# A change to a kernel

A Trainium2 kernel in raw Bass. Each change is traced through the code before it is run; then its result is given, and at the end why.

## The inputs

From the reference program:

~~~python
D_MODEL = 1024
BATCH = 1
SEQ = 1024
DEPTH = 1
NORM_EPS = 1e-6
RWKV_HEAD = 64
RWKV_HEADS = 8
RWKV_DIM = RWKV_HEADS * RWKV_HEAD
DECAY_LORA = 64
ICLR_LORA = 64
GATE_LORA = 160
GN_EPS = 64e-5
MLA_HEADS = 8
Q_LORA = 256
KV_LORA = 128
NOPE_DIM = 64
ROPE_DIM = 32
V_DIM = 64
ROPE_THETA = 10000.0
Q_BLOCK = 128
D_FF = 4 * D_MODEL
RWKV_SIZES = (RWKV_DIM, RWKV_DIM, RWKV_DIM, DECAY_LORA, ICLR_LORA, GATE_LORA)
RWKV_COLS = 3 * RWKV_DIM + DECAY_LORA + ICLR_LORA + GATE_LORA
IN_SIZES = (RWKV_COLS, Q_LORA, KV_LORA, ROPE_DIM, D_MODEL, D_MODEL)
IN_COLS = RWKV_COLS + Q_LORA + KV_LORA + ROPE_DIM + 2 * D_MODEL
kernel_name = 'hybrid_rwkv7_mla_gated_block'
_drawn_inputs = setup_inputs
def setup_inputs(seed: int = 0) -> dict:
    key = jax.random.key(seed)
    ks = jax.random.split(key, 32)
    f32 = jnp.float32
    L = DEPTH
    def nrm(k, shape, scale):
        return jax.random.normal(k, shape, f32) * scale
    def gain(k, shape):
        return 1.0 + 0.05 * jax.random.normal(k, shape, f32)
    return {
        'x': jax.random.normal(ks[0], (BATCH, SEQ, D_MODEL), f32),
        'positions': jnp.broadcast_to(jnp.arange(SEQ, dtype=jnp.int32)[None, :], (BATCH, SEQ)),
        'norm_mix': gain(ks[1], (L, D_MODEL)),
        'w_in': nrm(ks[2], (L, D_MODEL, IN_COLS), D_MODEL ** -0.5),
        'mu_shift': jax.random.uniform(ks[3], (L, RWKV_COLS), f32, 0.0, 1.0),
        'w0': jax.random.uniform(ks[4], (L, RWKV_DIM), f32, -6.0, 1.0),
        'w_up': nrm(ks[5], (L, DECAY_LORA, RWKV_DIM), 0.5 * DECAY_LORA ** -0.5),
        'a0': nrm(ks[6], (L, RWKV_DIM), 0.5),
        'a_up': nrm(ks[7], (L, ICLR_LORA, RWKV_DIM), 0.5 * ICLR_LORA ** -0.5),
        'g_up': nrm(ks[8], (L, GATE_LORA, RWKV_DIM), GATE_LORA ** -0.5),
        'k_k': 0.85 + 0.05 * jax.random.normal(ks[9], (L, RWKV_DIM), f32),
        'k_a': gain(ks[10], (L, RWKV_DIM)),
        'r_k': nrm(ks[11], (L, RWKV_HEADS, RWKV_HEAD), 0.1),
        'ln_w': gain(ks[12], (L, RWKV_DIM)),
        'ln_b': nrm(ks[13], (L, RWKV_DIM), 0.02),
        'w_o_rwkv': nrm(ks[14], (L, RWKV_DIM, D_MODEL), RWKV_DIM ** -0.5),
        'q_norm': gain(ks[15], (L, Q_LORA)),
        'w_uq': nrm(ks[16], (L, Q_LORA, MLA_HEADS * (NOPE_DIM + ROPE_DIM)), Q_LORA ** -0.5),
        'kv_norm': gain(ks[17], (L, KV_LORA)),
        'w_ukv': nrm(ks[18], (L, KV_LORA, MLA_HEADS * (NOPE_DIM + V_DIM)), KV_LORA ** -0.5),
        'w_o_mla': nrm(ks[19], (L, MLA_HEADS * V_DIM, D_MODEL), (MLA_HEADS * V_DIM) ** -0.5),
        'w_out': nrm(ks[20], (L, D_MODEL, D_MODEL), D_MODEL ** -0.5),
        'norm_ffn': gain(ks[21], (L, D_MODEL)),
        'w_ff_up': nrm(ks[22], (L, D_MODEL, D_FF), D_MODEL ** -0.5),
        'w_ff_down': nrm(ks[23], (L, D_FF, D_MODEL), D_FF ** -0.5),
        'norm_final': gain(ks[24], (D_MODEL,)),
    }
def setup_inputs(seed=0):
    import zlib
    import numpy as np
    out = dict(_drawn_inputs(seed))
    spreads = {}
    factors = {'w_up': 7.22,
     'k_k': 29.616,
     'k_a': 3.076,
     'ln_w': 17.054,
     'ln_b': 40.959,
     'q_norm': 8.0,
     'kv_norm': 8.0,
     'norm_ffn': 3.563,
     'r_k': 3.512}
    for name, (base, spread) in spreads.items():
        noise = np.random.default_rng([zlib.crc32(name.encode()), seed]).standard_normal(out[name].shape)
        drawn = base * np.exp(spread * noise) if base else spread * noise
        out[name] = jnp.asarray(drawn.astype(out[name].dtype))
    for name, factor in factors.items():
        out[name] = (out[name] * factor).astype(out[name].dtype)
    return out
~~~

## The kernel

This version passes the check below. Parts that the changes do not touch are left out, as marked.

~~~python
import numpy as np
import concourse.bass as bass
from concourse import mybir
from contextlib import ExitStack
F32, F32R, I32 = mybir.dt.float32, mybir.dt.float32r, mybir.dt.int32
ALU = mybir.AluOpType
ACT = mybir.ActivationFunctionType
AXX = mybir.AxisListType.X
P = 128
T, D, FF = 1024, 1024, 4096
NT, KD, NF = T // P, D // P, FF // P
HALF = 512
# ... lines 13 to 26 left out
NG = FF // (2 * P)
# ... lines 28 to 108 left out
UP_AT = {wp: n for n, wp in enumerate(UP_ORDER)}
# ... lines 110 to 112 left out
for _n, _wp in enumerate(UP_ORDER):
# ... lines 114 to 119 left out
ADDED = {cg: n + 1 for n, cg in enumerate(add_order())}
# ... lines 121 to 137 left out
def program(nc, a, out):
# ... lines 139 to 151 left out
    with ctx:
# ... lines 153 to 265 left out
        x_hi = (hT[1][:, 4:6, t0], hT[0][:, 4:6, t1])
        x_lo = (hT[1][:, 6:8, t0], hT[0][:, 6:8, t1])
        y_hi = (yh0[:], hT[1][:, 4:6, t1])
        y_lo = (yl0[:], hT[1][:, 6:8, t1])
        ylast = place(11, ("ylast_hi", [P, NG, HALF], F32R), ("ylast_lo", [P, NG, HALF], F32R))
        xlast = [x[:, 0:4, t1] for x in hT]
        wsm, = place(119, ("wsm", [P, HALF], F32))
        z_raw = [place(at, (f"z_raw{n}", [P, 2, HALF], F32))[0] for n, at in enumerate((107, 111, 119, 123))]
# ... lines 274 to 287 left out
        ps = [ctx.enter_context(nc.psum_tensor(f"bank{i}", [P, 512], F32)) for i in range(8)]
# ... lines 289 to 328 left out
        s_pe0 = sem("pT_first_evacuated")
        s_pe1 = sem("pT_second_evacuated")
        s_pv = sem("pv_done")
# ... lines 332 to 443 left out
        s_dh, s_dl = Again(s_pe0, 64), Again(s_pv, 32)
# ... lines 445 to 473 left out
        with nc.Block() as block:
            @block.sync
            def _(sp):
# ... lines 477 to 495 left out
                def store_chunk(w):
# ... lines 497 to 504 left out
                    elif n == NRC - 1:
                        sp.wait_ge(s_zl, 2)
                        for q in range(TAIL_STORES):
                            for m, src in enumerate((zhigh[q * TW:(q + 1) * TW, w % 2, 1:TQ + 1], zlow[q * TW:(q + 1) * TW, 0:TQ])):
# ... lines 509 to 620 left out
                for r, m in enumerate((0, 0, 1)):
# ... lines 622 to 676 left out
                def load_step(s):
# ... lines 678 to 680 left out
                    if s >= 2:
                        sp.wait_ge(*s_dl(down_splits(s - 3) + 2))
# ... lines 683 to 690 left out
                    if src_a is not None:
                        if two_sums and s % NS >= 4:
                            sp.wait_ge(*s_dl(down_splits(s - 2)))
# ... lines 694 to 744 left out
            def _(pool):
# ... lines 746 to 765 left out
                for w, sign in enumerate((-1.0, 1.0)):
# ... lines 767 to 795 left out
                for r in (0, CH):
                    for w, kind in enumerate((1, 0, 1)):
# ... lines 798 to 875 left out
            def _(act):
# ... lines 877 to 976 left out
                for n, (kind, g, j) in enumerate(OUTS):
# ... lines 978 to 1148 left out
                def tat_evac(i):
                    act.wait_ge(s_tam, i + 1)
                    for m, src in enumerate((ps[4][:, 0:256], ps[6][:, 256:512])):
# ... lines 1152 to 1353 left out
                def round_step(s):
# ... lines 1355 to 1363 left out
                    if q == len(DOWN) - 1:
                        nc.scalar.activation(x_hi[b][:, :, 0:3 * P], x_raw[b][:, :, 0:3 * P], ACT.Copy).then_inc(s_dh.sem, 1)
                        nc.scalar.activation(xlast[0][:, g // 4, (g % 4) * P:(g % 4 + 2) * P].rearrange("p (g t) -> p g t", t=P),
                                             x_raw[b][:, :, 3 * P:HALF], ACT.Copy).then_inc(s_dh.sem, 1)
                        return
                    nc.scalar.activation(x_hi[b], x_raw[b], ACT.Copy).then_inc(s_dh.sem, 1)
                    if DOWN[q][3] is not None:
                        act.wait_ge(*s_ys(down_sums(s)))
                    nc.scalar.activation(y_hi[b], yb_raw[b], ACT.Copy).then_inc(s_dh.sem, 1)
                def round_last(s):
                    g = 2 * (s % NS)
                    act.wait_ge(*s_ys(down_sums(s)))
                    nc.scalar.activation(ylast[0][:, g:g + 2, :], z_raw[s % 4][:], ACT.Copy).then_inc(s_dh.sem, 1)
# ... lines 1377 to 1451 left out
            def _(dve):
# ... lines 1453 to 1571 left out
                for n, (kind, g, j) in enumerate(OUTS):
# ... lines 1573 to 2070 left out
                def rest_step(s):
# ... lines 2072 to 2078 left out
                    dve.wait_ge(*s_dh(n + 1))
                    if q == len(DOWN) - 1:
                        g = 2 * (s % NS)
                        nc.vector.tensor_tensor(x_lo[b][:, :, 0:3 * P], x_raw[b][:, :, 0:3 * P], x_hi[b][:, :, 0:3 * P].bitcast(F32),
                                                ALU.subtract).then_inc(s_dl.sem, 1)
                        dve.wait_ge(*s_dh(n + 2))
                        hi, lo = [x[:, g // 4, (g % 4) * P:(g % 4 + 2) * P].rearrange("p (g t) -> p g t", t=P) for x in xlast]
                        nc.vector.tensor_tensor(lo, x_raw[b][:, :, 3 * P:HALF], hi.bitcast(F32), ALU.subtract).then_inc(s_dl.sem, 1)
                    else:
                        nc.vector.tensor_tensor(x_lo[b], x_raw[b], x_hi[b].bitcast(F32), ALU.subtract).then_inc(s_dl.sem, 1)
                        dve.wait_ge(*s_dh(n + 2))
                        nc.vector.tensor_tensor(y_lo[b], yb_raw[b], y_hi[b].bitcast(F32), ALU.subtract).then_inc(s_dl.sem, 1)
                def sum_last(s):
                    b = s % 2
                    dve.wait_ge(*s_dl(down_splits(s - 1) + 2))
                    dve.wait_ge(*s_ld[b](16 * down_loads(s)))
                    nc.vector.tensor_tensor(z_raw[s % 4][:], yb_raw[b], z_raw[s % 4][:], ALU.add).then_inc(s_ys.sem, 1)
                def rest_last(s):
                    g = 2 * (s % NS)
                    dve.wait_ge(*s_dh(down_splits(s + 2)))
                    nc.vector.tensor_tensor(ylast[1][:, g:g + 2, :], z_raw[s % 4][:], ylast[0][:, g:g + 2, :].bitcast(F32),
                                            ALU.subtract).then_inc(s_dl.sem, 1)
# ... lines 2101 to 2219 left out
            def _(pe):
# ... lines 2221 to 2235 left out
                def project_c(i, k0=0, k1=KD):
# ... lines 2237 to 2239 left out
                    for k in range(k0, k1):
# ... lines 2241 to 2243 left out
                        for m, (st, mv) in enumerate(((uT[0], wc_hi), (uT[1], wc_hi), (uT[0], wc_lo))):
                            ins = nc.tensor.matmul(ps[4 + i % 2][:, 0:CC], st[:, k, tok], mv[:, k, :],
# ... lines 2246 to 2268 left out
                def first_gate(g):
                    pe.wait_ge(s_wcl, KD + 1)
                    for k in range(KD):
                        for m, (st, mv) in enumerate(((ew_hi, uT[0]), (ew_lo, uT[0]), (ew_hi, uT[1]))):
                            ins = nc.tensor.matmul(ps[6 + g][:], st[:, k, :], mv[:, k, g * HALF:(g + 1) * HALF],
# ... lines 2274 to 2282 left out
                def project(n):
# ... lines 2284 to 2293 left out
                    if kind == "v":
                        tok = slice(j * P, (j + 1) * P)
                        terms = [(st[:, 2, tok], mv[:, 1, :]) for st, mv in ((cT[0], ukv_hi), (cT[1], ukv_hi), (cT[0], ukv_lo))]
                    elif kind == "k":
                        pe.wait_ge(s_ul, 3)
                        terms = [(st[:, 0, j * P:(j + 1) * P], mv[:, 2, g * HALF:(g + 1) * HALF])
                                 for st, mv in ((ukv_hi, cT[0]), (ukv_lo, cT[0]), (ukv_hi, cT[1]))]
                    else:
                        pe.wait_ge(s_ul, 2)
                        col = {"x": 2 * j * P, "rot": (2 * j + 1) * P, "q": (4 + j) * P}[kind]
                        terms = [(st[:, k, col:col + P], mv[:, k, g * HALF:(g + 1) * HALF]) for k in range(2)
                                 for st, mv in ((uq_hi, cT[0]), (uq_lo, cT[0]), (uq_hi, cT[1]))]
                    for m, (st, mv) in enumerate(terms):
                        ins = nc.tensor.matmul(bank[:], st, mv, start=(m == 0), stop=(m == len(terms) - 1))
# ... lines 2308 to 2374 left out
                def fill(bank, g, j0, j1):
                    for j in range(j0, j1):
                        k = j // 3
                        st, mv = ((fw_hi, uT[0]), (fw_lo, uT[0]), (fw_hi, uT[1]))[j % 3]
                        ins = nc.tensor.matmul(ps[bank][:], st[:, k, :], mv[:, k, g * HALF:(g + 1) * HALF],
# ... lines 2380 to 2425 left out
                def half_chunk(w, g):
# ... lines 2427 to 2437 left out
                    for k in range(KD):
                        for m, (st, mv) in enumerate(((w_hi, uT[0]), (w_lo, uT[0]), (w_hi, uT[1]))):
                            ins = nc.tensor.matmul(ps[2 * slot + g][:], st[:, slot, k, :], mv[:, k, g * HALF:(g + 1) * HALF],
# ... lines 2441 to 2519 left out
                tiles = ((0, 0), (1, 1), (0, 1), (1, 0))
                def naturals(i, c):
# ... lines 2522 to 2526 left out
                    for w, src in enumerate((ar[:, c, 0, tok], bT[:, c, tok], zk[:, c, tok], vT[:, i, c, :])):
                        ins = nc.tensor.transpose(ps[0][:, w * P:(w + 1) * P], src, ident[:])
                    ins.then_inc(s_tn, 1)
                def products(i, hs):
# ... lines 2531 to 2533 left out
                    for q in range(2):
                        c = 2 * hs + q
                        for h, m in tiles:
# ... lines 2537 to 2539 left out
                        for h, m in tiles:
# ... lines 2541 to 2568 left out
                def solve_a(i):
# ... lines 2570 to 2573 left out
                    for c in range(RC):
                        for m, h in tiles:
# ... lines 2576 to 2709 left out
                def branch(b, g, w, first=None):
                    src, sl = (yin, oin)[w], slice(g * HALF, (g + 1) * HALF)
                    for k in range(RC):
                        if first is not None:
                            pe.wait_ge(s_ctl, 6 + RC * first + k + 1)
                        for m, (st, mv_) in enumerate(((wo_hi, src[0]), (wo_lo, src[0]), (wo_hi, src[1]))):
                            ins = nc.tensor.matmul(ps[4 * b + 2 * g + w][:], st[:, b, w, k, :], mv_[:, k, sl],
# ... lines 2717 to 2755 left out
                def out_slice(n, k, parts=(0, 1, 2)):
                    i, sl = n // 2, slice((n % 2) * HALF, (n % 2 + 1) * HALF)
                    for m in parts:
                        st, mv_ = ((mg[0], wout_hi), (mg[1], wout_hi), (mg[0], wout_lo))[m]
                        ins = nc.tensor.matmul(ps[n % 4][:], st[:, k, i * P:(i + 1) * P], mv_[k][:, sl],
                                               start=(k == 0 and m == 0), stop=(k == KD - 1 and m == 2))
                    return ins
                pe.wait_ge(s_mgl, 2 * (KD - 1))
                for k in range(KD + 1):
                    if k < KD:
                        pe.wait_ge(s_wh, NW + k + 1)
                        if k == KD - 1:
                            pe.wait_ge(s_mgl, 2 * KD)
                        for n in range(2):
                            out_slice(n, k, (0, 1))
                    if k:
                        pe.wait_ge(s_wl, NW + k)
                        for n in range(2):
                            ins = out_slice(n, k - 1, (2,))
                            if k == KD:
                                ins.then_inc(s_hm, 1)
                for n in range(2, 2 * NT):
                    if n >= 4 and n % 2 == 0:
                        transpose_h(n // 2 - 2)
                    if n >= 4:
                        pe.wait_ge(s_h, n - 3)
                    for k in range(KD):
                        if n == 2 * NT - 1 and k == KD // 2:
                            transpose_h(NT - 2)
                        ins = out_slice(n, k)
                    ins.then_inc(s_hm, 1)
                def product(w, n, bank, place=None):
                    hi, lo = split[place or w]
                    pe.wait_ge(*s_upl(n + 1))
                    for k in range(4):
                        for m, (st, mv_) in enumerate(((hi, moving[w][0]), (lo, moving[w][0]), (hi, moving[w][1]))):
                            ins = nc.tensor.matmul(ps[bank][:], st[:, k, :], mv_[:, k, :], start=(k == 0 and m == 0), stop=(k == 3 and m == 2))
                    ins.then_inc(s_f, 1)
                def pair(g, par, n, first, more, rows=None):
                    if more:
                        pe.wait_ge(s_c1, g)
                        product("A11", n, (par + 1) % 2)
                        n = n + 1
                    if rows is not None:
                        pe.wait_ge(*s_hTl(rows))
                    if not first:
                        pe.wait_ge(s_add, 7 * g - 6)
                    product("A22", n, 6)
                    if more:
                        if not first:
                            pe.wait_ge(s_add, 7 * g - 5)
                        product("A12", n + 1, 7)
                        n = n + 1
                    pe.wait_ge(s_add, 7 * g - 4)
                    product("S2", n + 1, 2)
                    pe.wait_ge(s_add, 7 * g - 3)
                    product("S1", n + 2, 3)
                    pe.wait_ge(s_add, 7 * g - 2)
                    product("S4", n + 3, 4)
                    pe.wait_ge(s_add, ADDED["W", g - 1] if not more else 7 * g)
                    product("S3", n + 4, 5)
                pe.wait_ge(s_h, 2 * NT - 3)
                pe.wait_ge(*s_hTl(8))
                product("A11", 0, 0)
                pe.wait_ge(s_h, 2 * NT - 2)
                product("A11", 1, 1, "A22")
                transpose_h(NT - 1)
                pe.wait_ge(*s_hTl(17))
                product("A12", 2, 4)
                product("A12", 3, 5, "S3")
                pe.wait_ge(s_h, 2 * NT)
                pe.wait_ge(*s_hTl(19))
                product("S2", 4, 2)
                product("S1", 5, 3)
                pe.wait_ge(*s_hTl(20))
                pe.wait_ge(s_add, ADDED["C11", 0])
                product("S4", 6, 4)
                pe.wait_ge(*s_hTl(24))
                pe.wait_ge(s_add, ADDED["C11", 1])
                product("S3", 7, 5)
                pair(1, 1, 8, True, True, 28)
                with pe.Fori(1, NG // 2 - 1) as j:
                    pair(2 * j, 0, 14 * j + 1, False, True)
                    pair(2 * j + 1, 1, 14 * j + 8, False, True)
                pair(NG - 2, 0, UP_AT["A11", NG - 1], False, True)
                pair(NG - 1, 1, UP_AT["A22", NG - 2], False, False)
# ... lines 2842 to 2855 stand in the diff
                        pe.wait_ge(s_add, ADDED["Y", NG - 1])
                    elif q == 1:
                        pe.wait_ge(s_add, 7 * NG)
                    else:
                        pe.wait_ge(s_acc, down_adds(q - 2))
                    at = [down_splits(NS * q + g - 1) + 2 for g in range(NS)]
                    for g in range(2):
                        step(q, g, at[g], None, g == 0, False, range(4))
                    with pe.Fori(1, NS // 2 - 1) as j:
                        for g in range(2):
                            step(q, g, (at[4] - at[2]) * (j - 1) + at[2 + g], None, False, False, range(4))
                    for g in range(NS - 2, NS):
                        step(q, g % 2, at[g], None, False, g == NS - 1, range(4))
                q = len(DOWN) - 1
                pe.wait_ge(s_acc, down_adds(q - 2))
                for g in range(NS):
                    step(q, g % 2, down_splits(NS * q + g - 1) + 2, 2 * g, g == 0, g == NS - 1, range(3))
                pe.wait_ge(*s_dl(down_splits(ND - 1)))
                for g in range(NG):
                    x = [p[:, g // 4, (g % 4) * P:(g % 4 + 1) * P] for p in xlast]
                    y = [p[:, g, :] for p in ylast]
                    for m, (st, mv_) in enumerate(((x[0], y[0]), (x[1], y[0]), (x[0], y[1]))):
                        ins = nc.tensor.matmul(ps[3][:], st, mv_, start=(g == 0 and m == 0), stop=(g == NG - 1 and m == 2))
                ins.then_inc(s_dp.sem, 1)
_INS = ['x', 'positions', 'norm_mix', 'w_in', 'mu_shift', 'w0', 'w_up', 'a0', 'a_up', 'g_up', 'k_k', 'k_a', 'r_k', 'ln_w',
        'ln_b', 'w_o_rwkv', 'q_norm', 'w_uq', 'kv_norm', 'w_ukv', 'w_o_mla', 'w_out', 'norm_ffn', 'w_ff_up', 'w_ff_down',
        'norm_final']
def kernel(**inputs):
    import concourse.bacc as bacc
    from concourse.bass_utils import run_bass_kernel_spmd
    nc = bacc.Bacc("TRN2", target_bir_lowering=False, num_devices=1)
    arrays, aps = {}, {}
    for name in _INS:
        v = np.ascontiguousarray(inputs[name])
        arrays[f"in_{name}"] = v
        aps[name] = nc.dram_tensor(f"in_{name}", v.shape, mybir.dt.from_np(v.dtype), kind="ExternalInput").ap()
    out = nc.dram_tensor("out_0", (1, T, D), F32, kind="ExternalOutput").ap()
    program(nc, aps, out)
    r = run_bass_kernel_spmd(nc, [arrays], core_ids=[0])
    return r.results[0]["out_0"]
~~~

## The check

Each version is built for the chip and then run in the instruction-level simulator with its race detector on. The run must end, and the outputs must be finite and agree with the reference within bounds. A version can fail by a data race, a semaphore race, a deadlock, NaN or inf, wrong values, a read of memory that it has not written, or a refusal by the build. The simulator fills memory that was never written with NaN and refuses most reads of bytes that still belong to an earlier tile. The race detector takes semaphore waits and drains, with what follows from them, as order. Queue order serves between TensorE's matmuls and transposes, except in the row-tile case below; on another engine it does not order a compute instruction's write after an earlier compute instruction's read, whatever the distance. It also counts as data races, when nothing orders them, two engines on one PSUM bank and 32-partition quadrant, reads included; two matmuls from different row tiles of one tiling mode into one bank and quadrant; and two Pool instructions in which different Q7 cores both read or both write the same 16 partitions, the cores being counted from each operand's start partition. A wait on an engine's compute instruction covers its earlier compute instructions. Most reads of SBUF or PSUM bytes last written under another tensor's name are refused, padding included.

## Change 1, to the kernel above

~~~diff
--- before.py
+++ after.py
@@ -2842,14 +2842,18 @@
                 pe.wait_ge(s_add, ADDED["C21", NG - 2])
                 product("A22", len(UP_ORDER) - 1, 6)
                 def step(q, b, splits, done, start, stop, tiles):
-                    pe.wait_ge(*s_dl(splits))
-                    for t in tiles:
-                        for w in range(2):
-                            x = [p[b][:, w, t * P:(t + 1) * P] for p in (x_hi, x_lo)]
-                            y = [p[:, done + w, :] for p in ylast] if len(tiles) == 3 else [p[b][:, w, :] for p in (y_hi, y_lo)]
-                            for m, (st, mv_) in enumerate(((x[0], y[0]), (x[1], y[0]), (x[0], y[1]))):
-                                ins = nc.tensor.matmul(ps[4 * (q % 2) + t][:], st, mv_, start=(start and w == 0 and m == 0),
-                                                       stop=(stop and w == 1 and m == 2))
+                    pe.wait_ge(*s_dl(splits - 1))
+                    for ms in ((0, 1), (2,)):
+                        if 2 in ms:
+                            pe.wait_ge(*s_dl(splits))
+                        for t in tiles:
+                            for w in range(2):
+                                x = [p[b][:, w, t * P:(t + 1) * P] for p in (x_hi, x_lo)]
+                                y = [p[:, done + w, :] for p in ylast] if len(tiles) == 3 else [p[b][:, w, :] for p in (y_hi, y_lo)]
+                                for m in ms:
+                                    st, mv_ = ((x[0], y[0]), (x[1], y[0]), (x[0], y[1]))[m]
+                                    ins = nc.tensor.matmul(ps[4 * (q % 2) + t][:], st, mv_, start=(start and w == 0 and m == 0),
+                                                           stop=(stop and w == 1 and m == 2))
                     ins.then_inc(s_dp.sem, 1)
                 for q in range(len(DOWN) - 1):
                     if q == 0:
~~~

### Trace

**Step 1. The hunk.**
There is one hunk, inside `step` on the TensorE queue.
- The opening wait drops from `s_dl(splits)` to `s_dl(splits - 1)`.
- A new outer loop `for ms in ((0, 1), (2,))` runs all tiles and both `w` with terms 0 and 1, then waits for `s_dl(splits)` and runs all tiles and both `w` with term 2.
- Buffers read: `x_hi[b]`, `x_lo[b]`, `y_hi[b]`, `y_lo[b]`, or `ylast` in the last pass. Banks written: `ps[4 * (q % 2) + t]`. Semaphores: `s_dl` waited on, `s_dp` incremented at the end.

**Step 2. Accumulation order in the banks.**
Does splitting the terms break a PSUM group? Take q = 0, g = 0, tiles 0 to 3, banks 4·0+t.
- Bank 0 gets (w0,m0) with start, then (w0,m1), (w1,m0), (w1,m1). Banks 1, 2 and 3 follow with the same four.
- In the second sweep bank 0 gets (w0,m2), (w1,m2), and so on.
- Start is true only for `start and w == 0 and m == 0`, which is still the first matmul into each bank. Stop is true for w=1, m=2, still the last into each bank.

Each bank holds one group, and the Trainium skill's PSUM page says a start clears bits in its own bank only. A middle step (start and stop both false) adds 24 matmuls, six per bank, as before. The sums contain the same products, so the reordering itself is sound.

**Step 3. The completion increment.**
`ins.then_inc(s_dp.sem, 1)` stands after both sweeps. `ins` is then t = 3, w = 1, m = 2 (t = 2 in the last pass), the final matmul in issue order. One increment per step remains, so the consumers' counts of `s_dp` do not shift, and the buffers are released only after all reads have been issued ahead of that matmul.

**Step 4. The wait values.**
The argument is `down_splits(NS * q + g - 1) + 2` for straight steps. In the `Fori` it is `(at[4] - at[2]) * (j - 1) + at[2 + g]`, an expression from which 1 is subtracted. The body of `down_splits` is left out. In the printed DVE code, each step of `rest_step` gives `s_dl` exactly two increments, so the `+ 2` names the second and `splits - 1` names the first. If the count before the step is N, the first sweep waits for N+1 and the second for N+2. All printed increments of `s_dl` come from VectorE (`rest_step`, `rest_last`), so the value N+1 is reached by one definite instruction.

**Step 5. What N+1 guarantees in an ordinary pass.**
The DVE lines in the else arm, in order:
- `dve.wait_ge(*s_dh(n + 1))`
- `nc.vector.tensor_tensor(x_lo[b], x_raw[b], x_hi[b]...).then_inc(s_dl.sem, 1)`, giving N+1
- `dve.wait_ge(*s_dh(n + 2))`
- `nc.vector.tensor_tensor(y_lo[b], yb_raw[b], y_hi[b]...).then_inc(s_dl.sem, 1)`, giving N+2

The ScalarE lines in `round_step`, in order:
- `x_hi[b]` written, `s_dh` +1 (n+1)
- a possible `act.wait_ge(*s_ys(down_sums(s)))`
- `y_hi[b]` written, `s_dh` +1 (n+2)

So N+1 implies that `x_lo[b]` is done and, through `s_dh(n + 1)`, that `x_hi[b]` is done. It says nothing about the ScalarE copy into `y_hi[b]`, which is signalled only by n+2.

**Step 6. What the first sweep reads.**
Terms 0 and 1 are `(x[0], y[0])` and `(x[1], y[0])`. In the ordinary passes `y = [p[b][:, w, :] for p in (y_hi, y_lo)]`, so `y[0]` is `y_hi[b]`. Term 0 with w = 0, t = 0 is the first matmul after the lowered wait, and it already takes `y_hi[b][:, 0, :]` as its moving operand.

Does some other edge order the `y_hi` write before it?
- Could n be offset so that n+1 already includes `y_hi`? The definition of n is in the left-out lines, but DVE needs `y_hi` for `y_lo` and waits for n+2 just before it. The last-pass arm has the same shape, waiting for n+2 before reading the second rounded piece. With two ScalarE increments per step, n+1 is the `x_hi` one.
- Could the PE wait directly on `s_dh` in `step`? The whole body of `step` is in the diff, and it has no such wait.
- Could the surrounding waits help? For q = 0 the pass waits on `s_add`, for q = 1 on `7 * NG`, and later on `s_acc`, once per pass and before the steps. They concern the banks and earlier adds, not this step's rounding.

Nothing closes it. The ScalarE write of `y_hi[b]` and the TensorE read of it are unordered.

**Step 7. Trips by hand.**
- q = 0, g = 0, b = 0: PE passes at N+1 and reads `yh0`. The ScalarE write to `yh0` may still be running, since it follows the `x_hi` copy while DVE works on `x_lo`.
- g = 1, b = 1: PE reads `hT[1][:, 4:6, t1]`, the same gap.
- A middle step in the `Fori`, b = 0: `yh0` still holds data from two steps earlier if the ScalarE copy is late, so stale values are possible as well.
- For a pass with `DOWN[q][3]` not None, the `y_hi` copy also waits on `s_ys`, which can widen the gap.

The second sweep waits for N+2, which implies n+2 and so covers `y_hi` and `y_lo`; but that comes after the first sweep's reads.

**Step 8. The last pass.**
There `len(tiles) == 3`, `y` is `ylast`, and x covers tiles 0 to 2, columns 0 to 3P. N+1 is `x_lo[b][:, :, 0:3 * P]`, which waited for the matching `x_hi`. The second increment belongs to `xlast`, read only in the closing loop after `s_dl(down_splits(ND - 1))`. When each `ylast` pair is written depends on left-out call order, but the lowered wait drops only this step's second `s_dl` increment, which is the `xlast` remainder. This pass appears unharmed.

**Step 9. Weighing.**
Banks, flags, counts and release all hold. The fault is the unordered pair of the ScalarE write of `y_hi[b]` and the TensorE read in terms 0 and 1. It is there from the first down step and has no ordering edge on any schedule. Stale values are a possible consequence if the copy runs late, but that depends on timing. A race detector working from semaphore order is expected to report the access first, as a data race.

Verdict before the run: it fails with a data race (chance of passing: 4 in 100).

### Result

The version failed with a data race.

~~~text
RaceCondition: Single-core race (core 0)
READ(mg_lo) without proper synchronization with prior op WRITE(mg_lo) which is Activation instruction #875, but this READ is only synchronized with Activation instructions through #874.
Prior Instruction I-3414 : ACT Activation out=[dt.float32r@mg_lo_set+4608:[[8192, 128], [1024, 2], [1, 512]]] in=[dt.float32@down_raw1_set+2048:[[8192, 128], [1024, 2], [1, 512]], 0, 1, 0] func=ActivationFunctionType.Copy  update:S[pT_first_evacuated]++1
Current Instruction I-14757 :  PE Matmult wait:S[pv_done]>=35 out=[dt.float32@bank0_set:[[512, 128], [1, 512]]] in=[dt.float32r@mg_lo_set+4608:[[8192, 128], [1, 512]], dt.float32r@mg_hi_set+4608:[[8192, 128], [1, 128]]] start_tensor_calc=False stop_tensor_calc=False tile_size=(128, 128) tile_position=(0, 0) 
~~~

## Trying a fix

Step 6 found it. The PE matmul I-14757, behind `S[pv_done]>=35` (32 + 3, N+1 for the second step), reads the bytes that Activation #875 (I-3414) rounds into `y_hi`; it is ordered only through #874. It is enough that N+1 implies n+2, and swapping two VectorE lines supplies that.

~~~diff
--- before.py
+++ after.py
@@ -2086,6 +2086,6 @@
                         nc.vector.tensor_tensor(lo, x_raw[b][:, :, 3 * P:HALF], hi.bitcast(F32), ALU.subtract).then_inc(s_dl.sem, 1)
                     else:
+                        dve.wait_ge(*s_dh(n + 2))
                         nc.vector.tensor_tensor(x_lo[b], x_raw[b], x_hi[b].bitcast(F32), ALU.subtract).then_inc(s_dl.sem, 1)
-                        dve.wait_ge(*s_dh(n + 2))
                         nc.vector.tensor_tensor(y_lo[b], yb_raw[b], y_hi[b].bitcast(F32), ALU.subtract).then_inc(s_dl.sem, 1)
                 def sum_last(s):
~~~

The increment N+1 now follows the wait for n+2, so it covers `x_hi`, `y_hi` and `x_lo`, while `y_lo` still overlaps the first sweep. No count changes. The new risk is a cycle, if the `s_ys` sum before `y_hi` needed this step's `x_lo`; VectorE issued nothing between the swapped lines, so only another engine in left-out code could close one. The last pass, whose `ylast` order is partly left out, carries the remaining doubt. Chance of passing: 90 in 100.

The patched version passed the check.

The run confirms that, with N+1 behind n+2, the check finds no fault and no deadlock; the patched version was not run on a chip. The patch cures the fault but adds more order than needed: the `x_lo[b]` subtract, which never reads `y_hi[b]`, can no longer overlap ScalarE's copy into it. The split sweep, its lowered opening wait and its second wait for the full count remain. That the 32 in 35 is a base rests on the left-out `Again`.

## Why change 1 failed

The rule comes from the Trainium skill's overview: engines run in parallel and synchronize only through semaphores. Before the change, `s_dl(splits)` protected the read of `y_hi[b]`, because the second VectorE subtract follows `dve.wait_ge(*s_dh(n + 2))`. A chip could multiply stale or half-written data, so it could be harmed too.

The trace in hindsight. The forecast was right, and step 6 decided it: `y[0]` is `y_hi[b]`, while N+1 covered only the x half.

One claim goes too far. Step 9 says the fault "is there from the first down step". The message names a matmul on `y_hi[1]`, not the g = 0 reads of `yh0` that step 7 listed first and that precede it on the queue. Those drew no report. The printed `pe.wait_ge(s_add, ADDED["Y", NG - 1])` may order them, if the adds it counts come after this step's rounding, but that code is left out. So step 6 in saying that nothing closes the gap, step 7's g = 0 trip, and step 9's "no ordering edge on any schedule" were not shown for g = 0.

The two-increments count of steps 4 and 5 agrees with the message, though step 4 rested on the left-out `down_splits`. Step 8 rested on left-out call order. The patched version leaves the last pass's VectorE arm alone and keeps the lowered wait there, so its passing run bears step 8 out as far as the check goes.

To carry over. When a wait is lowered to start part of a matmul group early, list every operand of that part and find which engine's increment covers each one: a later VectorE count may have been carrying a ScalarE write as well.
